# A change to a kernel

A Trainium2 kernel in raw Bass. Each change is traced through the code before it is run; then its result is given, and at the end why.

## The inputs

From the reference program:

~~~python
D_MODEL = 1024
BATCH = 1
SEQ = 256
DEPTH = 2
RMS_EPS = 1e-6
D_FF = 2816
SSD_WIDTH = D_MODEL
SSD_HEADDIM = 64
SSD_HEADS = SSD_WIDTH // SSD_HEADDIM
SSD_GROUPS = 2
SSD_HPG = SSD_HEADS // SSD_GROUPS
SSD_STATE = 128
SSD_CONV = 5
SSD_CHUNK = 128
SSD_XBC = SSD_WIDTH + 2 * SSD_GROUPS * SSD_STATE
MLA_HEADS = 8
MLA_Q_LORA = D_MODEL // 4
MLA_KV_LORA = D_MODEL // 8
MLA_NOPE = 64
MLA_ROPE = 32
MLA_QK = MLA_NOPE + MLA_ROPE
MLA_V = 64
MLA_WIDTH = MLA_HEADS * MLA_V
ROPE_BASE = 10000.0
ATTN_BLOCK = 128
CONV_WIDTH = D_MODEL // 2
CONV_GROUPS = 8
CONV_K = 3
D_MIX = SSD_WIDTH + MLA_WIDTH + CONV_WIDTH
IN_SIZES = (SSD_WIDTH, SSD_XBC, 2 * SSD_HEADS, MLA_Q_LORA, MLA_KV_LORA, MLA_ROPE, CONV_WIDTH, CONV_WIDTH, CONV_WIDTH)
D_IN = SSD_WIDTH + SSD_XBC + 2 * SSD_HEADS + MLA_Q_LORA + MLA_KV_LORA + MLA_ROPE + 3 * CONV_WIDTH
A_HEADS = 8
A_HEAD_DIM = 64
A_V_DIM = 2 * A_HEAD_DIM
A_WIDTH = A_HEADS * A_V_DIM
B_HEADS = 8
B_QK_DIM = 64
B_V_DIM = 128
CHUNK = 64
def setup_inputs(seed=0):
    out = dict(first_inputs(seed))
    for name, value in second_inputs(seed + 1).items():
        if name != "x":
            out[name + "_2"] = value
    return out
def setup_inputs(seed=0):
    import zlib
    import numpy as np
    out = dict(_drawn_inputs(seed))
    spreads = {}
    factors = {'mla_q_head_norm': 2.903,
     'norm_g_2': 7.29,
     'q_norm_g_2': 8.0,
     'k_norm_g_2': 8.0,
     'lambda_qk_2': 4.959,
     'attn_norm_g_2': 8.0,
     'conv_b_2': 31.373,
     'igate_b_2': 64.0,
     'mlstm_norm_g_2': 8.0}
    for name, (base, spread) in spreads.items():
        noise = np.random.default_rng([zlib.crc32(name.encode()), seed]).standard_normal(out[name].shape)
        drawn = base * np.exp(spread * noise) if base else spread * noise
        out[name] = __import__('jax').numpy.asarray(drawn.astype(out[name].dtype))
    for name, factor in factors.items():
        out[name] = (out[name] * factor).astype(out[name].dtype)
    return out
~~~

## The kernel

This version passes the check below. Parts that the changes do not touch are left out, as marked.

~~~python
from contextlib import ExitStack
import concourse.bass as bass
import numpy as np
from concourse import mybir
F32 = mybir.dt.float32
F32R = mybir.dt.float32r
I32 = mybir.dt.int32
ALU = mybir.AluOpType
ACT = mybir.ActivationFunctionType
AX = mybir.AxisListType
D = 1024
S = 256
FF = 2816
L = 2
EPS = 1e-6
# ... lines 16 to 32 left out
def offsets(items):
    at, out = 0, {}
# ... lines 35 to 39 left out
COL_AT, NCOL = offsets(COLS)
ROW_AT, NROW = offsets(ROWS)
# ... lines 42 to 70 left out
class Queues:
# ... lines 72 to 86 left out
    def _add(self, s, waits):
        todo = list(waits)
        while todo:
# ... lines 90 to 124 left out
class Program:
    def __init__(self, nc, ctx, io, stages, plan=None):
# ... lines 127 to 129 left out
        self.plan = [] if plan is None else plan
        self.taken = self.sent = self.split = 0
        self.raw_free = [None] * NRAW
        self.split_free = [None] * NSPLIT
        self.blocks = {}
        at = 0
        self.w_at = []
# ... lines 137 to 143 stand in the diff
        self.bank_free = [None] * 8
        self.nstage = 0
        self.allocate()
    def P(self, f, *w):
        return self.q.put("pe", f, *w)
    def V(self, f, *w):
        return self.q.put("dve", f, *w)
    def A(self, f, *w):
        return self.q.put("act", f, *w)
    def G(self, f, *w):
        return self.q.put("pool", f, *w)
# ... lines 155 to 161 left out
    def arena(self, name, shape, at, dt=F32, base=None):
# ... lines 163 to 165 left out
        off = (self.arena0 if base is None else base) + at
        assert off + n <= self.nc.sbuf_usable_end, (name, off + n - self.nc.sbuf_usable_end)
        return self.nc.alloc_sbuf_tensor_at(name, shape, dt, offset=off), at + (n + 31) // 32 * 32
    def allocate(self):
# ... lines 170 to 174 left out
        self.XTH = self.fixed("XTH", [128, 8, S], F32R)
        self.XTL = self.fixed("XTL", [128, 8, S], F32R)
# ... lines 177 to 190 left out
        self.EYE, self.LE, self.GE, self.LT, self.GT, self.BLK64, self.NEG, self.ONE = (
# ... lines 192 to 194 left out
        self.PS = [self.ctx.enter_context(self.nc.psum_tensor(f"bank{i}", [128, 512], F32)) for i in range(8)]
        mk = lambda n, s, a, dt=F32, base=None: self.arena(n, s, a, dt, base)
        self.FR, a = mk("FR", [128, 11264], 0, F32R)
        self.SG, a = mk("SG", [128, 2, 2, 512], a)
        self.H, a = mk("H", [128, 2, 2, 512], a)
        self.QTQ, _ = mk("QTQ", [96, 8, S], 0)
        self.QTK, _ = mk("QTK", [96, 8, S], 16384)
        m = 32768
        self.XBG, m = mk("XBG", [128, 2, 4, 260], m)
        self.XC, m = mk("XC", [128, 12, S], m)
        p1 = m
        self.SM, m = mk("SM", [128, 2, 448], m)
# ... lines 207 to 212 left out
        self.DA, m = mk("DA", [128, 2, 2, 128], m)
        self.DT, m = mk("DT", [128, 2, 32], m)
        self.SPT, m = mk("SPT", [128, 7, 64], m)
        self.EX, m = mk("EX", [128, 128], m)
        self.RBC, m = mk("RBC", [128, 2, S], m)
        self.LBH, m = mk("LBH", [128, 512], m, F32R)
        p4 = m
        self.CH, m = mk("CHC", [128, 4, S], m)
        self.PR, m = mk("PR", [128, 4, 258], m)
        self.CW, m = mk("CW", [128, 4, S], m)
# ... lines 223 to 252 left out
        self.BC, h = mk("BC", [128, 8, S], h)
# ... lines 254 to 265 left out
        self.RBC2, h = mk("RBC2", [128, 2, S], h)
        self.SQ, _ = mk("SQ", [128, 2, D], 0, base=self.xn_at)
    def col(self, name, l, i=0, n=1):
        at = COL_AT[name, l] + i
        return self.COL[:, at:at + n]
    def row(self, name, l, n):
        at = ROW_AT[name, l]
        return self.ROW[:, at:at + n]
# ... lines 274 to 279 left out
    def ahead(self):
# ... lines 281 to 283 left out
        while self.split < min(n, self.taken + NSPLIT):
            while self.sent < min(n, self.split + NRAW):
                j = self.sent
                _, _, _, nk, _, w = self.plan[j]
                at, size = self.w_at[j], nk * w
                src = self.io["WALL"][at:at + 128 * size].rearrange("(p n) -> p n", p=128)
                dst = self.RAW[:, j % NRAW, 0:size]
                self.blocks[j] = self.q.dma("sp", f"w{j % NRAW}", lambda e, d=dst, s=src: e.dma_start(d, s),
# ... lines 292 to 298 left out
            a = self.A(lambda e, hi=hi, raw=raw: e.activation(hi, raw, ACT.Copy), landed, self.split_free[j % NSPLIT])
            b = self.V(lambda e, hi=hi, lo=lo, raw=raw: e.tensor_tensor(lo, raw, hi.bitcast(F32), ALU.subtract),
# ... lines 301 to 309 left out
        self.ahead()
        nk, w = what[3], what[5]
        v = lambda t: t[:, j % NSPLIT, 0:nk * w].rearrange("p (k n) -> p k n", k=nk)
        return v(self.WH), v(self.WL), self.blocks.pop((j, "s"), None)
    def used(self, step):
        self.split_free[self.taken % NSPLIT] = step
        self.taken += 1
# ... lines 317 to 323 stand in the diff
    def free(self, banks, *steps):
        for x in (banks if isinstance(banks, (list, tuple)) else [banks]):
            self.bank_free[x] = list(steps)
    def run(self, gen):
        while True:
            try:
                next(gen)
                self.work()
            except StopIteration as e:
                return e.value
    def fill(self, n):
        while n and self.side:
            try:
                next(self.side[0])
                self.work()
                n -= 1
            except StopIteration:
                self.side.pop(0)
        if not self.side:
            self.work()
    def work(self):
        while self.back:
            try:
                return next(self.back[0])
            except StopIteration:
                self.back.pop(0)
    def settle(self):
        while self.back:
            self.work()
    def drain(self):
        while self.side:
            self.fill(1)
    def mm(self, out, lhs, rhs, start, stop, *w):
        return self.P(lambda e: e.matmul(out, lhs, rhs, start=start, stop=stop, skip_group_check=True), *w)
    def tr(self, out, in_, rows, *w):
        return self.P(lambda e: e.transpose(out, in_, self.EYE[0:rows, 0:rows]), *w)
    def lin(self, name, l, c0, w, xh, xl, ks, step, ready):
        b = self.pair()
        for k0 in ks[::step]:
            hi, lo, made = self.take(name, l, k0, step, c0, w)
            for kk in range(step):
                k = k0 + kk
                for t in range(2):
                    o = self.PS[b[t]][:, 0:w]
                    s = slice(128 * t, 128 * t + 128)
                    st = k == ks[0]
                    self.mm(o, xh[:, k, s], hi[:, kk, :], st, False, made, ready(k), self.bank_free[b[t]] if st else None)
                    self.mm(o, xl[:, k, s], hi[:, kk, :], False, False)
# ... lines 372 to 378 stand in the diff
        b = self.pair()
        for k0 in range(0, 8, 2):
            hi, lo, made = self.take(name, l, k0, 2, c0, 512)
            for kk in range(2):
                k = k0 + kk
                for c in range(4):
                    o = self.PS[b[c // 2]][:, 256 * (c % 2):256 * (c % 2) + 256]
                    f = slice(128 * c, 128 * c + 128)
                    st = k == 0 and c % 2 == 0
                    self.mm(o, hi[:, kk, f], self.XTH[:, k, :], st, False, made, self.xt[k],
                            self.bank_free[b[c // 2]] if st else None)
                    self.mm(o, hi[:, kk, f], self.XTL[:, k, :], False, False)
# ... lines 391 to 397 stand in the diff
        return self.G(lambda e: e.tensor_tensor(out, out, self.HM[:, 0:n], ALU.pow), a)
    def split_T(self, bank, cols, hi, lo, scales, *w):
        n = len(scales)
        width = cols // n
        last = []
        for i, g in enumerate(scales):
            p = self.PS[bank][:, i * width:(i + 1) * width]
            h, x = hi[:, i * width:(i + 1) * width], lo[:, i * width:(i + 1) * width]
            if g is None:
                a = self.A(lambda e, h=h, p=p: e.activation(h, p, ACT.Copy), *w)
            else:
                a = self.A(lambda e, h=h, p=p, g=g: e.activation(h, p, ACT.Copy, scale=g), *w)
            last.append((a, h, x, p, g))
        end = []
        for i, (a, h, x, p, g) in enumerate(last):
            aw = last[-1][0]
            if g is None:
                end.append(self.V(lambda e, h=h, x=x, p=p: e.tensor_tensor(x, p, h.bitcast(F32), ALU.subtract), aw))
            else:
                end.append(self.V(lambda e, h=h, x=x, p=p, g=g: e.scalar_tensor_tensor(
                    x, p, g, h.bitcast(F32), ALU.mult, ALU.subtract), aw))
        self.free(bank, end[-1])
        return [last[-1][0], end[-1]]
    def to_T(self, src, nchunk, hi, lo, gains, ready):
        done = []
        for c in range(0, nchunk, 2):
            b = self.tbank()
            m = min(2, nchunk - c)
            for i in range(m):
                for t in range(2):
                    s = self.tr(self.PS[b][:, 256 * i + 128 * t:256 * i + 128 * t + 128],
                                src[:, t, 128 * (c + i):128 * (c + i) + 128], 128, ready[t], self.bank_free[b])
            h = hi[:, c:c + m, :].rearrange("p c s -> p (c s)")
            x = lo[:, c:c + m, :].rearrange("p c s -> p (c s)")
            done.append(self.split_T(b, 256 * m, h, x, gains[c:c + m], s))
        return [d for d in done for d in d]
    def new_x(self, n, ready):
# ... lines 435 to 442 left out
        at = 8 * self.nstage
        for c in range(4 * n, 4 * n + 4, 2):
            d = self.to_T2(c, [self.col(name, st[1], c), self.col(name, st[1], c + 1)], ready)
            self.xt[c] = self.xt[c + 1] = d
        for t in range(2):
            o = self.SS[:, at + 2 * t + n:at + 2 * t + n + 1]
            self.x_sq.append(self.A(lambda e, o=o, t=t, n=n: e.activation(
                self.JUNK[:, :], self.X[:, t, 512 * n:512 * n + 512], ACT.Square, accum_out=o), ready[t], self.x_sq[-1:]))
        if n == 1:
            r = self.SS[:, at + 4:at + 6]
            i = self.SS[:, at:at + 4].rearrange("p (t n) -> p t n", t=2)
            v = self.V(lambda e, r=r, i=i: e.tensor_tensor(r, i[:, :, 0], i[:, :, 1], ALU.add), self.x_sq)
            self.rstd = r
            self.rstd_ready = self.power(r, r, 1.0 / D, EPS, -0.5, v)
            self.x_sq = self.x_sq[-1:]
    def to_T2(self, c, gains, ready):
        b = self.tbank()
        for i in range(2):
            for t in range(2):
                s = self.tr(self.PS[b][:, 256 * i + 128 * t:256 * i + 128 * t + 128],
                            self.X[:, t, 128 * (c + i):128 * (c + i) + 128], 128, ready[t], self.bank_free[b])
# ... lines 464 to 466 left out
    def rstd_rows(self, dst):
        tb = self.tbank()
        v = []
        for t in range(2):
            v.append(self.V(lambda e, t=t, r=self.rstd: e.tensor_scalar(
                dst[:, 1, 128 * t:128 * t + 128], self.EYE, r[:, t:t + 1], None, ALU.mult), self.rstd_ready))
        for t in range(2):
            s = self.mm(self.PS[tb][:, 128 * t:128 * t + 128], self.ONE, dst[:, 1, 128 * t:128 * t + 128], t == 0, True,
                        v, self.bank_free[tb])
        a = self.A(lambda e: e.activation(dst[:, 0, :], self.PS[tb][:, 0:256], ACT.Copy), s)
        self.free(tb, a)
        return self.A(lambda e: e.activation(dst[:, 1, :], dst[:, 0, :], ACT.Square), a)
# ... lines 479 to 490 left out
    def ffn(self, l, which):
# ... lines 492 to 495 left out
        done = {}
# ... lines 497 to 529 left out
    def softplus(self, x, out, T, n, *w):
        c = [T[:, i, 0:n] for i in range(5)]
        m = self.V(lambda e: e.scalar_tensor_tensor(c[0], x, -1.0, x, ALU.mult, ALU.max), *w)
        e_ = self.A(lambda e: e.activation(c[1], c[0], ACT.Exp, scale=-1.0), m)
        yield
        v = self.V(lambda e: e.tensor_scalar(c[2], c[1], 2.0, None, ALU.add), e_)
        v = self.V(lambda e: e.reciprocal(c[2], c[2]), v)
        v = self.V(lambda e: e.tensor_tensor(c[3], c[1], c[2], ALU.mult), v)
        v = self.V(lambda e: e.tensor_tensor(c[2], c[3], c[3], ALU.mult), v)
        v = self.V(lambda e: e.tensor_scalar(c[4], c[2], 1.0 / 17, None, ALU.mult), v)
        yield
        for k in range(7, 0, -1):
            if k == 3:
                yield
            v = self.V(lambda e, k=k: e.scalar_tensor_tensor(c[4], c[4], 1.0 / (2 * k + 1), c[2], ALU.add, ALU.mult), v)
        v = self.V(lambda e: e.scalar_tensor_tensor(c[4], c[4], 1.0, c[3], ALU.add, ALU.mult), v)
        v = self.V(lambda e: e.tensor_scalar(c[0], x, 0.0, None, ALU.max), v)
        return self.V(lambda e: e.scalar_tensor_tensor(out, c[4], 2.0, c[0], ALU.mult, ALU.add), v)
    def rope_tables(self):
        s = self.sb_pos
        T = self.XN
# ... lines 551 to 565 left out
        for which, shift in ((0, np.pi / 2), (1, 0.0)):
            k = T[:, 0, 128:224]
            r = T[:, 0, 256:352]
            v = self.V(lambda e, s=shift: e.tensor_scalar(k, ang, 1 / two_pi, s / two_pi, ALU.mult, ALU.add), v)
            v = self.V(lambda e: e.tensor_scalar(k, k, 12582912.0, -12582912.0, ALU.add, ALU.add), v)
            v = self.V(lambda e: e.scalar_tensor_tensor(r, k, -parts[0], ang, ALU.mult, ALU.add), v)
            for c in parts[1:]:
                v = self.V(lambda e, c=c: e.scalar_tensor_tensor(r, k, -c, r, ALU.mult, ALU.add), v)
            yield
            v = self.V(lambda e, s=shift: e.tensor_scalar(r, r, float(s), HALF, ALU.add, ALU.min), v)
# ... lines 576 to 580 left out
    def setup(self):
# ... lines 582 to 600 left out
        self.back.append(self.rope_tables())
# ... lines 602 to 606 left out
    def head_norm(self, src, sq, n, width, *w):
        st = self.stat(n)
        a = self.A(lambda e: e.activation(sq, src, ACT.Square), *w)
        v = self.V(lambda e: e.tensor_reduce(st, sq.rearrange("p (n w) -> p n w", n=n), AX.X, ALU.add), a)
        return st, self.power(st, st, 1.0 / width, EPS, -0.5, v)
    def mix(self, l):
        q = self.q
# ... lines 614 to 621 stand in the diff
        b, m = self.run(self.lin_x("w_in", l, 2560, 448))
        sm = []
        for t in range(2):
# ... lines 625 to 630 stand in the diff
            b, m = yield from self.lin_feat("w_in", l, c0)
# ... lines 632 to 642 stand in the diff
                src = self.XBG[:, i, c, :]
                w = lambda tap, ch=ch: self.col("ssd_conv_w", l, 12 * tap + ch)
                v = self.V(lambda e, o=o, src=src, w=w, ch=ch: e.tensor_scalar(
                    o, src[:, 0:256], w(0), self.col("ssd_conv_b", l, ch), ALU.mult, ALU.add), ev)
                for tap in range(1, 5):
# ... lines 648 to 657 stand in the diff
            r2 = self.RBC[:, 1, :].unsqueeze(1).to_broadcast([128, 2, S])
            ch = []
            for h in range(2):
                v = self.V(lambda e, h=h, b=b: e.tensor_tensor(
                    self.CH[:, 2 * h:2 * h + 2, :], self.PS[b[h]][:, :].rearrange("p (c s) -> p c s", c=2), r2, ALU.mult), m, rbc)
                self.free(b[h], v)
                ch.append(v)
            b, m = yield from self.lin_feat("w_in", l, 4032)
            pr = []
            for h in range(2):
                v = self.V(lambda e, h=h, b=b: e.tensor_tensor(
                    self.PR[:, 2 * h:2 * h + 2, 1:257], self.PS[b[h]][:, :].rearrange("p (c s) -> p c s", c=2),
# ... lines 670 to 676 stand in the diff
                v = self.V(lambda e, o=o, c=c, w=w: e.tensor_scalar(o, self.PR[:, c, 0:256], w(0), None, ALU.mult), pr)
# ... lines 678 to 693 stand in the diff
                b, m = yield from self.lin_x("w_in", l, 512 * n)
                for t in range(2):
                    a = self.A(lambda e, t=t, n=n, b=b: e.activation(
                        self.ZS[:, t, 512 * n:512 * n + 512], self.PS[b[t]][:, :], ACT.Silu, scale=rs[:, t:t + 1]), m, rsr)
# ... lines 698 to 703 stand in the diff
            a1 = self.A(lambda e, t=t, s1=s1: e.activation(self.QK[:, t, 0:3, :].rearrange("p a b -> p (a b)")[:, 0:256],
                                                     self.SM[:, t, 32:288], ACT.Square, accum_out=s1), sm)
            a2 = self.A(lambda e, t=t, s2=s2: e.activation(self.QK[:, t, 3:5, :].rearrange("p a b -> p (a b)")[:, 0:128],
                                                     self.SM[:, t, 288:416], ACT.Square, accum_out=s2), sm)
            r1 = self.power(s1, s1, 1.0 / 256, EPS, -0.5, a1)
            r2 = self.power(s2, s2, 1.0 / 128, EPS, -0.5, a2)
# ... lines 710 to 716 stand in the diff
        lat = self.to_T(src, 3, lh, ll, [self.col("mla_q_norm", l, 0), self.col("mla_q_norm", l, 1),
                                         self.col("mla_kv_norm", l)], rq)
        self.fill(1)
        qk_w = []
        for c0, w in ((0, 512), (512, 256)):
            b, m = self.run(self.lin("mla_w_uq", l, c0, w, lh, ll, [0, 1], 2, lambda k: lat))
            for t in range(2):
                a = self.A(lambda e, t=t, b=b, c0=c0, w=w: e.activation(
                    self.QK[:, t, 0:8, :].rearrange("p a b -> p (a b)")[:, c0:c0 + w], self.PS[b[t]][:, 0:w], ACT.Copy), m)
# ... lines 726 to 728 left out
        for n in range(2):
            b, m = self.run(self.lin("mla_w_ukv", l, 512 * n, 512, lh2, ll2, [0], 1, lambda k: lat))
            for t in range(2):
                p = self.PS[b[t]][:, :].rearrange("p (h x) -> p h x", h=4)
                self.A(lambda e, t=t, n=n, p=p: e.activation(self.QK[:, t, 8 + 4 * n:12 + 4 * n, 0:64], p[:, :, 0:64], ACT.Copy), m)
                a = self.A(lambda e, t=t, n=n, p=p: e.activation(
                    self.MV[:, t, 256 * n:256 * n + 256].rearrange("p (h x) -> p h x", h=4), p[:, :, 64:128], ACT.Copy), m)
                self.free(b[t], a)
                qk_w.append(a)
        for t in range(2):
            qk_w.append(self.G(lambda e, t=t: e.tensor_copy(
                self.QK[:, t, 8:16, 64:96], self.SM[:, t, 416:448].unsqueeze(1).to_broadcast([128, 8, 32])), sm))
        qk_ready = []
        for t in range(2):
# ... lines 743 to 745 left out
            a = self.A(lambda e, flat=flat, sq=sq: e.activation(sq, flat, ACT.Square), qk_w, qk_ready)
            self.fill(1)
            v = self.V(lambda e, st=st, sq=sq: e.tensor_reduce(st, sq.rearrange("p (n w) -> p n w", n=16), AX.X, ALU.add), a)
            r = self.power(st, st, 1.0 / 96, EPS, -0.5, v)
            self.fill(1)
            v = self.V(lambda e, t=t, st=st: e.tensor_tensor(self.QK[:, t, :, :], self.QK[:, t, :, :],
                                                  st.unsqueeze(2).to_broadcast([128, 16, 96]), ALU.mult), r)
            for i, nm in ((0, "mla_q_head_norm"), (8, "mla_k_head_norm")):
                v = self.V(lambda e, t=t, i=i, nm=nm: e.tensor_tensor(
                    self.QK[:, t, i:i + 8, :], self.QK[:, t, i:i + 8, :],
                    self.row(nm, l, 96).unsqueeze(1).to_broadcast([128, 8, 96]), ALU.mult), v)
            self.fill(1)
            cos = self.ROPE[:, t, 0:16].unsqueeze(1).to_broadcast([128, 16, 16])
            sin = self.ROPE[:, t, 48:64].unsqueeze(1).to_broadcast([128, 16, 16])
            x1, x2 = self.QK[:, t, :, 64:80], self.QK[:, t, :, 80:96]
            v = self.rotate(x1, x2, cos, sin, [self.XN[:, t, 256 * i:256 * i + 256].rearrange("p (a b) -> p a b", a=16)
# ... lines 762 to 781 stand in the diff
                for t in range(2):
                    s = self.tr(self.PS[b][0:96, 256 * i + 128 * t:256 * i + 128 * t + 128],
                                self.QK[:, t, g + i, :], 128, qk_ready, self.bank_free[b])
            o = (self.QTQ, self.QTK)[g // 8][:, g % 8:g % 8 + 2, :]
            a = self.A(lambda e, o=o, b=b: e.activation(o.rearrange("p a s -> p (a s)"), self.PS[b][0:96, :], ACT.Copy), s)
            self.free(b, a)
            qt.append(a)
# ... lines 789 to 802 stand in the diff
            mx = self.stat(2)
            v = self.V(lambda e, b=b, mx=mx: e.tensor_reduce(
                mx, self.PS[b][:, :].rearrange("p (t k) -> p t k", t=2), AX.X, ALU.max), s)
            v = self.V(lambda e, mx=mx: e.tensor_scalar(mx, mx, -SC, None, ALU.mult), v)
            i = h % 2
            for t in range(2):
                a = self.A(lambda e, t=t, b=b, mx=mx, i=i, h=h: e.activation(
                    self.MP[:, i, t, :], self.PS[b][:, 256 * t:256 * t + 256], ACT.Exp, bias=mx[:, t:t + 1], scale=SC,
# ... lines 811 to 813 left out
        def flip(h):
            i = h % 2
            tb = self.tbank()
            for t in range(2):
                for kt in range(2):
                    s = self.tr(self.PS[tb][:, 256 * kt + 128 * t:256 * kt + 128 * t + 128],
                                self.MP[:, i, t, 128 * kt:128 * kt + 128], 128, state[h], self.bank_free[tb])
# ... lines 821 to 825 left out
        def values(h):
            i = h % 2
            for t in range(2):
                for kt in range(2):
                    s = self.mm(self.PS[2 + t][:, 64 * h:64 * h + 64], self.MPT[:, i, kt, 128 * t:128 * t + 128],
# ... lines 831 to 834 left out
        for h in range(10):
# ... lines 836 to 839 left out
            self.fill(1)
            if 1 <= h < 9:
                flip(h - 1)
            self.fill(1)
        r = self.V(lambda e: e.reciprocal(sums, sums), state.get("x"), q.last("act"))
        mo = []
        for t in range(2):
            v = self.V(lambda e, t=t: e.tensor_tensor(
                self.MO[:, t, :].rearrange("p (h x) -> p h x", h=8), self.PS[2 + t][:, :].rearrange("p (h x) -> p h x", h=8),
                sums[:, 8 * t:8 * t + 8].unsqueeze(2).to_broadcast([128, 8, 64]), ALU.mult), r, s)
            self.free(2 + t, v)
            st, r2 = self.head_norm(self.MO[:, t, :], self.XN[:, 0, 512 * t:512 * t + 512], 8, 64, v)
            self.fill(1)
            v = self.V(lambda e, t=t, st=st: e.tensor_tensor(
# ... lines 854 to 886 stand in the diff
        for dst, src, i in ((self.RB[64:128, :], self.io["SELC"][0], 1), (self.LBH[0:64, :], self.io["LBC"][0], 2)):
            rbz.append(q.dma("pool", f"s{i}", lambda e, dst=dst, src=src: e.dma_start(dst, src), last))
        tb = self.tbank()
        for t in range(2):
            for d in range(2):
                s = self.mm(self.PS[tb][:, 256 * t + 128 * d:256 * t + 128 * d + 128], self.DA[:, t, d, :],
                            (self.LE, self.GE)[d], t == 0 and d == 0, True, self.bank_free[tb], da)
        ps = self.PS[tb]
        a1 = self.A(lambda e: e.activation(self.LBH[64:128, :], ps[64:128, :], ACT.Copy), s, rbz)
        a2 = self.A(lambda e: e.activation(self.RB[0:64, 0:512], ps[0:64, :], ACT.Copy), s)
        v1 = self.V(lambda e: e.tensor_tensor(self.AC[32:64, :], ps[32:64, :], self.RB[32:64, 0:512].bitcast(F32), ALU.subtract), a2)
        v0 = self.V(lambda e: e.tensor_copy(self.AC[0:32, :], self.RB[0:32, 0:512].bitcast(F32)), v1)
        v2 = self.V(lambda e: e.tensor_tensor(self.LBH[96:128, :], ps[96:128, :], self.LBH[96:128, :].bitcast(F32), ALU.subtract), a1, v0)
        self.free(tb, v2)
        ac, lb = [v0, v1], [a1, v2]
        tb = self.tbank()
        for t in range(2):
            for d in range(2):
                at = 64 * t + 32 * d
                s = self.mm(self.PS[tb][:, at:at + 16], (self.LE, self.GE)[d], self.DA[:, t, d, 0:16],
                            t == 0 and d == 0, True, self.bank_free[tb])
                s = self.mm(self.PS[tb][:, at + 16:at + 32], (self.GT, self.LT)[d], self.DA[:, t, d, 0:16], False, True)
        ex = self.A(lambda e, tb=tb: e.activation(self.EX[:, :], self.PS[tb][:, 0:128], ACT.Exp), s)
        self.free(tb, ex)
        xs_ready = [[], []]
        for t in range(2):
            for c in range(0, 8, 4):
                tb = self.tbank()
                for i in range(4):
                    s = self.tr(self.PS[tb][:, 128 * i:128 * i + 128], self.XC[:, c + i, 128 * t:128 * t + 128], 128,
                                self.xc, self.bank_free[tb])
                a = self.A(lambda e, t=t, c=c, tb=tb: e.activation(self.XS[:, t, 128 * c:128 * c + 512], self.PS[tb][:, :], ACT.Copy), s)
                self.free(tb, a)
                xs_ready[t].append(a)
        tb = self.tbank()
        for t in range(2):
            for g in range(2):
                s = self.tr(self.PS[tb][:, 256 * t + 128 * g:256 * t + 128 * g + 128],
                            self.XC[:, 8 + g, 128 * t:128 * t + 128], 128, self.xc, self.bank_free[tb])
        btk = self.A(lambda e, tb=tb: e.activation(self.BTK[:, :, :].rearrange("p t n -> p (t n)"), self.PS[tb][:, :], ACT.Copy), s)
        self.free(tb, btk)
        tb = self.tbank()
        for t in range(2):
            for g in range(2):
                ts = slice(128 * t, 128 * t + 128)
                s = self.mm(self.PS[tb][:, 256 * t + 128 * g:256 * t + 128 * g + 128], self.XC[:, 8 + g, ts],
                            self.XC[:, 10 + g, ts], t == 0 and g == 0, True, self.bank_free[tb])
        cb = []
        for d, msk in ((0, self.LE), (1, self.GE)):
            cb.append(self.V(lambda e, d=d, msk=msk, tb=tb: e.tensor_tensor(
                self.CBM[:, d, :, :, :].rearrange("p t g s -> p (t g) s"), self.PS[tb][:, :].rearrange("p (a s) -> p a s", a=4),
                msk.unsqueeze(1).to_broadcast([128, 4, 128]), ALU.mult), s))
        self.free(tb, cb[-1])
        out_pair = {}
        def wout(n):
            ks = [12, 13, 14, 15, 8, 9, 10, 11] + list(range(8))
            b = self.pair()
            for k0 in ks[::2]:
                hi, lo, made = self.take("w_out", l, k0, 2, 512 * n, 512)
                for k in (k0, k0 + 1):
                    for t in range(2):
                        o = self.PS[b[t]][:, :]
                        s = slice(128 * t, 128 * t + 128)
                        self.mm(o, mh[:, k, s], hi[:, k - k0, :], k == 12, False, made, y_done[k],
                                self.bank_free[b[t]] if k == 12 else None)
                        self.mm(o, ml[:, k, s], hi[:, k - k0, :], False, False)
# ... lines 953 to 959 stand in the diff
            return self.G(lambda e: e.tensor_tensor(
                self.XD[:, d, :].rearrange("p (h x) -> p h x", h=16), self.XS[:, t, :].rearrange("p (h x) -> p h x", h=16),
                self.DT[:, t, 16 * d:16 * d + 16].unsqueeze(2).to_broadcast([128, 16, 64]), ALU.mult), *w)
        rb_step = {}
        rb_read = [None] * 4
        def seg_rows(n):
            k, hq = n // 4, n % 4
            rb_step[n] = self.G(lambda e: e.tensor_tensor(
                self.RB[0:64, 512 * hq:512 * hq + 512].rearrange("p (h s) -> p h s", h=4),
                self.SEL[0:64, 512 * hq:512 * hq + 512].rearrange("p (h s) -> p h s", h=4),
                self.AC[0:64, 128 * k:128 * k + 128].unsqueeze(1).to_broadcast([64, 4, 128]), ALU.mult),
# ... lines 971 to 976 left out
        for d, t in ((1, 1), (0, 0)):
            x_ = xd(t, d, xs_ready)
            at = 64 * t + 32 * d + 16
            g_ = self.G(lambda e, d=d, at=at: e.tensor_tensor(
                self.XDD[:, :].rearrange("p (h x) -> p h x", h=16), self.XD[:, d, :].rearrange("p (h x) -> p h x", h=16),
                self.EX[:, at:at + 16].unsqueeze(2).to_broadcast([128, 16, 64]), ALU.mult), x_, ex, prev)
            for g in range(2):
                b = 2 + g
                s = self.mm(self.PS[b][:, :], self.BTK[:, t, 128 * g:128 * g + 128], self.XDD[:, 512 * g:512 * g + 512],
                            True, True, g_, btk, self.bank_free[b])
                prev = s
                a = self.A(lambda e, d=d, g=g, b=b: e.activation(self.STT[:, d, 512 * g:512 * g + 512], self.PS[b][:, :], ACT.Copy), s)
# ... lines 989 to 998 left out
        def seg(n):
            k, hq = n // 4, n % 4
            t, d, i, b = k // 2, k % 2, n % 4, 2 + n % 2
            s = self.mm(self.PS[b][:, :], self.LBH[:, 128 * k:128 * k + 128], self.RB[:, 512 * hq:512 * hq + 512],
                        True, True, rb_step[n], lb, rbz, self.bank_free[b])
# ... lines 1004 to 1007 left out
            if n % 2:
                v = self.A(lambda e, e_=e_, b=b: e.activation(e_, self.PS[b][:, :], ACT.Relu, scale=-1.0), s, et_free[i])
# ... lines 1010 to 1014 left out
            a = self.A(lambda e, e_=e_, sg=sg: e.activation(e_, e_, ACT.Exp, scale=sg), v)
            g = hq // 2
            made[n] = self.V(lambda e, e_=e_, d=d, t=t, g=g: e.tensor_tensor(
                e_.rearrange("p (h s) -> p h s", h=4), e_.rearrange("p (h s) -> p h s", h=4),
                self.CBM[:, d, t, g, :].unsqueeze(1).to_broadcast([128, 4, 128]), ALU.mult), a, cb)
        def apply(n):
# ... lines 1021 to 1024 left out
            for hh in range(4):
                h = 4 * hq + hh
                s = self.mm(self.PS[g][:, 64 * (h % 8):64 * (h % 8) + 64], e_[:, 128 * hh:128 * hh + 128],
# ... lines 1028 to 1032 left out
        def finish(t):
            nonlocal yt_free
            d = 1 - t
            at = 64 * t + 32 * d
# ... lines 1037 to 1078 left out
        self.tset = [6, 7]
# ... lines 1080 to 1083 left out
        self.pairs = [(0, 1), (2, 3)]
        self.add_x(lambda n: w0 if n == 0 else wout(1), 1.0)
        self.pairs = [(0, 1), (2, 3), (4, 5)]
# ... lines 1087 to 1094 left out
    def flip_x(self, src, c0, c1, hi, lo, gains, ready, *w):
        done = []
# ... lines 1097 to 1107 left out
    def hyb(self, l):
# ... lines 1109 to 1114 left out
        for dst, src, i in ((self.RB2[64:128, :], self.io["SELC"][1], 1), (self.LBM[0:64, :], self.io["LBC"][1][:, 0:256], 2)):
# ... lines 1116 to 1120 left out
        self.pairs = [(4, 5), (6, 7)]
        self.tset = [3]
# ... lines 1123 to 1132 left out
        rbc = self.rstd_rows(self.RBC2)
# ... lines 1134 to 1146 left out
        def bqk(g, c0):
            b, m = yield from self.lin_feat("w_in_2", l, c0)
            rb = self.RBC2[:, 0, :].unsqueeze(1).to_broadcast([128, 2, S])
            ev = []
# ... lines 1151 to 1157 left out
        def conv(g, ev):
            for c in range(4 * g, 4 * g + 4):
                w = lambda tap, c=c: self.col("conv_w_2", l, 8 * tap + c)
                v = self.V(lambda e, c=c, w=w: e.tensor_scalar(self.BC[:, c, :], self.BX[:, c, 0:256], w(0),
                                                               self.col("conv_b_2", l, c), ALU.mult, ALU.add), ev)
                for tap in (1, 2, 3):
                    v = self.V(lambda e, c=c, w=w, tap=tap: e.scalar_tensor_tensor(
                        self.BC[:, c, :], self.BX[:, c, tap:tap + 256], w(tap), self.BC[:, c, :], ALU.mult, ALU.add), v)
                cv.append(v)
                yield
            if g == 1:
                for i in range(2):
                    o = self.BC[:, 4 * i:4 * i + 4, :]
                    bc.append(self.A(lambda e, o=o: e.activation(o, o, ACT.Silu), cv))
        cv = []
        def chain():
# ... lines 1174 to 1208 left out
            rb = []
# ... lines 1210 to 1225 left out
        ev = [[], []]
# ... lines 1227 to 1239 left out
        def qk_post(j):
            nm = ("q_norm_g_2", "k_norm_g_2")[j]
            rd = []
            for t in range(2):
                src = qh[j][:, t, :]
# ... lines 1245 to 1362 left out
        self.side = [qk_lin(0), qk_lin(1), gate(2048, self.VA, ACT.Copy, va, got), bos(),
                     gate(8208, self.GA, ACT.Sigmoid, ga, heads_done), gate(3072, self.AZ, ACT.Silu, az, qd[1]), bz(),
                     gate(9232, self.GB, ACT.Sigmoid, gb, heads_done), wb()]
# ... lines 1366 to 1371 left out
        def num(h, i, v):
            for t in range(2):
                o = self.PS[2][:, 130 * t:130 * t + 129]
                for st in range(t + 1):
                    at = 128 * t if st == 0 else 256
# ... lines 1377 to 1384 left out
        for h in range(8):
            i = 2 * (h % 2)
            lo_, c = 64 * (h % 2), h // 2
            for st in range(2):
                at, t0, w = (0, 0, 256) if st == 0 else (256, 128, 128)
                s2 = self.mm(self.PS[1][:, at:at + w], self.LBM[:, 128 * st:128 * st + 128],
                             self.RB2[:, 256 * h + t0:256 * h + t0 + w], st == 0, st == 1, seg_ready, ld, self.bank_free[1])
            for st in range(2):
                at, t0, w = (0, 0, 256) if st == 0 else (256, 128, 128)
# ... lines 1394 to 1454 left out
        for h in range(8):
# ... lines 1456 to 1465 left out
            sm = self.stat(4)
# ... lines 1467 to 1472 left out
            for r in range(2):
                for t, c0, c1 in ((0, 0, 128), (1, 128, 384)):
                    a1 = self.A(lambda e, r=r, t=t, c0=c0, c1=c1, i=i, mx=mx, sm=sm: e.activation(
                        self.PA[:, i, r, c0:c1], self.PS[r][:, c0:c1], ACT.Exp, bias=mx[:, 3 * r + t:3 * r + t + 1],
                        scale=0.125, accum_out=sm[:, 2 * t + r:2 * t + r + 1]), v, pf)
# ... lines 1478 to 1513 left out
        self.drain()
        self.settle()
        self.tset = [0, 1, 2, 3]
# ... lines 1517 to 1535 left out
        self.pairs = [(0, 1), (2, 3), (4, 5)]
        self.tset = [6, 7]
# ... lines 1538 to 1555 left out
def dram(nc, arrays):
    io = {n: nc.dram_tensor(f"in_{n}_dram", a.shape, mybir.dt.from_np(a.dtype), kind="ExternalInput").ap()
          for n, a in arrays.items()}
    io["out"] = nc.dram_tensor("out_0_dram", (1, S, D), F32, kind="ExternalOutput").ap()
# ... lines 1560 to 1599 left out
~~~

## The check

Each version is built for the chip and then run in the instruction-level simulator with its race detector on. The run must end, and the outputs must be finite and agree with the reference within bounds. A version can fail by a data race, a semaphore race, a deadlock, NaN or inf, wrong values, a read of memory that it has not written, or a refusal by the build. The simulator fills memory that was never written with NaN and refuses most reads of bytes that still belong to an earlier tile. The race detector takes semaphore waits and drains, with what follows from them, as order. Queue order serves between TensorE's matmuls and transposes, except in the row-tile case below; on another engine it does not order a compute instruction's write after an earlier compute instruction's read, whatever the distance. It also counts as data races, when nothing orders them, two engines on one PSUM bank and 32-partition quadrant, reads included; two matmuls from different row tiles of one tiling mode into one bank and quadrant; and two Pool instructions in which different Q7 cores both read or both write the same 16 partitions, the cores being counted from each operand's start partition. A wait on an engine's compute instruction covers its earlier compute instructions. Most reads of SBUF or PSUM bytes last written under another tensor's name are refused, padding included.

## Change 1, to the kernel above

~~~diff
--- before.py
+++ after.py
@@ -137,7 +137,7 @@
         for b in self.plan:
             self.w_at.append(at)
             at += 128 * b[3] * b[5]
-        self.side, self.back = [], []
+        self.side, self.back, self.held = [], [], []
         self.pairs = [(0, 1), (2, 3), (4, 5)]
         self.tset = [6, 7]
         self.npair = self.ntr = self.stat_at = 0
@@ -317,7 +317,14 @@
         self.ahead()
     def pair(self):
         self.npair += 1
-        return self.pairs[self.npair % len(self.pairs)]
+        while self.pairs[self.npair % len(self.pairs)] in self.held:
+            self.npair += 1
+        b = self.pairs[self.npair % len(self.pairs)]
+        self.held.append(b)
+        return b
+    def done(self, b, m):
+        self.held.remove(b)
+        return b, m
     def tbank(self):
         self.ntr += 1
         return self.tset[self.ntr % len(self.tset)]
@@ -372,7 +379,7 @@
                     m = self.mm(o, xh[:, k, s], lo[:, kk, :], False, k == ks[-1])
             self.used(m)
             yield
-        return b, m
+        return self.done(b, m)
     def lin_x(self, name, l, c0, w=512):
         return self.lin(name, l, c0, w, self.XTH, self.XTL, list(range(8)), 2, lambda k: self.xt[k])
     def lin_feat(self, name, l, c0):
@@ -391,7 +398,7 @@
                     m = self.mm(o, lo[:, kk, f], self.XTH[:, k, :], False, k == 7)
             self.used(m)
             yield
-        return b, m
+        return self.done(b, m)
     def power(self, out, in_, scale, bias, expo, *w):
         n = out.shape[1]
         a = self.V(lambda e: e.tensor_scalar(out, in_, scale, bias, ALU.mult, ALU.add), *w)
@@ -614,8 +621,8 @@
         self.settle()
         xt_last = self.barrier()
         rs, rsr = self.rstd, self.rstd_ready
-        rbc = self.rstd_rows(self.RBC)
-        self.pairs = [(4, 5), (2, 3)]
+        self.pairs = [(4, 5), (6, 7)]
+        self.tset = [0, 1]
         pads = [self.V(lambda e, i=i: e.memset(self.XBG[:, i, :, :], 0.0)) for i in range(2)]
         pads.append(self.V(lambda e: e.memset(self.DA[:, :, :, :], 0.0)))
         pads.append(self.V(lambda e: e.memset(self.PR[:, :, :], 0.0)))
@@ -625,6 +632,7 @@
             sm.append(self.A(lambda e, t=t, b=b: e.activation(self.SM[:, t, :], self.PS[b[t]][:, 0:448], ACT.Copy,
                                                               scale=rs[:, t:t + 1]), m, rsr))
             self.free(b[t], sm[t])
+        rbc = self.rstd_rows(self.RBC)
         conv_free = [None, None]
         self.xc = []
         def xbc(g, c0):
@@ -632,11 +640,17 @@
             i = g % 2
             ev = []
             rb = self.RBC[:, 0, :].unsqueeze(1).to_broadcast([128, 2, S])
+            while g == 2 and not conved:
+                self.work()
             for h in range(2):
                 ev.append(self.V(lambda e, h=h, b=b: e.tensor_tensor(
                     self.XBG[:, i, 2 * h:2 * h + 2, 2:258],
                     self.PS[b[h]][:, :].rearrange("p (c s) -> p c s", c=2), rb, ALU.mult), m, conv_free[i], pads, rbc))
                 self.free(b[h], ev[h])
+            self.back.append(conv(g, ev))
+        conved = []
+        def conv(g, ev):
+            i = g % 2
             for c in range(4):
                 ch = 4 * g + c
                 o = self.XC[:, ch, :]
@@ -648,10 +662,12 @@
                     v = self.V(lambda e, o=o, src=src, w=w, tap=tap: e.scalar_tensor_tensor(
                         o, src[:, tap:tap + 256], w(tap), o, ALU.mult, ALU.add), v)
                 conv_free[i] = v
-                if c < 3:
-                    yield
-            o = self.XC[:, 4 * g:4 * g + 4, :]
-            self.xc.append(self.A(lambda e, o=o: e.activation(o, o, ACT.Silu), v))
+                yield
+            conved.append(v)
+            if g == 2:
+                for i in range(3):
+                    o = self.XC[:, 4 * i:4 * i + 4, :]
+                    self.xc.append(self.A(lambda e, o=o: e.activation(o, o, ACT.Silu), conved))
         yc = []
         def gated():
             b, m = yield from self.lin_feat("w_in", l, 3008)
@@ -670,7 +686,18 @@
                     self.CH[:, 2 * h:2 * h + 2, :], ALU.mult), m, ch, pads)
                 self.free(b[h], v)
                 pr.append(v)
-            cv = []
+            self.back.append(conv2(pr))
+            b, m = yield from self.lin_feat("w_in", l, 3520)
+            while not cv:
+                self.work()
+            for h in range(2):
+                w_ = self.CW[:, 2 * h:2 * h + 2, :].rearrange("p c s -> p (c s)")
+                y = self.V(lambda e, h=h, b=b, w_=w_: e.tensor_tensor(w_, self.PS[b[h]][:, :], w_, ALU.mult), m, cv)
+                self.free(b[h], y)
+                yc.append(y)
+            self.back.append(conv_norm())
+        cv = []
+        def conv2(pr):
             for c in range(4):
                 w = lambda tap, c=c: self.col("conv_w", l, 4 * tap + c)
                 o = self.CW[:, c, :]
@@ -678,16 +705,38 @@
                 for tap in (1, 2):
                     v = self.V(lambda e, o=o, c=c, w=w, tap=tap: e.scalar_tensor_tensor(
                         o, self.PR[:, c, tap:tap + 256], w(tap), o, ALU.mult, ALU.add), v)
-                if c % 2:
-                    yield
+                yield
             rb = self.RBC[:, 0, :].unsqueeze(1).to_broadcast([128, 4, S])
-            v = self.G(lambda e: e.tensor_tensor(self.CW[:, :, :], self.CW[:, :, :], rb, ALU.mult), v)
-            b, m = yield from self.lin_feat("w_in", l, 3520)
+            cv.append(self.G(lambda e: e.tensor_tensor(self.CW[:, :, :], self.CW[:, :, :], rb, ALU.mult), v))
+        def conv_norm():
+            sqc = self.A(lambda e: e.activation(self.CH[:, :, :], self.CW[:, :, :], ACT.Square), yc)
+            cr = []
+            yield
             for h in range(2):
+                tb = self.tbank()
+                s = self.mm(self.PS[tb][:, :], self.BLK64, self.CH[:, 2 * h:2 * h + 2, :].rearrange("p c s -> p (c s)"),
+                            True, True, sqc, self.bank_free[tb])
+                o = self.PR[:, :, :].rearrange("p c s -> p (c s)")[:, 512 * h:512 * h + 512]
+                a = self.A(lambda e, o=o, tb=tb: e.activation(o, self.PS[tb][:, :], ACT.Copy, scale=1.0 / 64, bias=EPS), s, yc)
+                self.free(tb, a)
+                a = self.A(lambda e, o=o: e.activation(o, o, ACT.Sqrt), a)
+                yield
+                v = self.V(lambda e, o=o: e.reciprocal(o, o), a)
                 w_ = self.CW[:, 2 * h:2 * h + 2, :].rearrange("p c s -> p (c s)")
-                y = self.V(lambda e, h=h, b=b, w_=w_: e.tensor_tensor(w_, self.PS[b[h]][:, :], w_, ALU.mult), m, v)
-                self.free(b[h], y)
-                yc.append(y)
+                v = self.V(lambda e, o=o, w_=w_: e.tensor_tensor(w_, w_, o, ALU.mult), v)
+                cr.append(v)
+                yield
+            for c in range(4):
+                g = self.col("conv_out_norm", l, c)
+                a = self.A(lambda e, c=c, g=g: e.activation(mh[:, 12 + c, :], self.CW[:, c, :], ACT.Copy, scale=g), cr)
+                v = self.V(lambda e, c=c, g=g: e.scalar_tensor_tensor(
+                    ml[:, 12 + c, :], self.CW[:, c, :], g, mh[:, 12 + c, :].bitcast(F32), ALU.mult, ALU.subtract), a)
+                y_done[12 + c] = [a, v]
+                yield
+        mh = self.FR[:, 0:4096].rearrange("p (c s) -> p c s", s=S)
+        ml = self.FR[:, 4096:8192].rearrange("p (c s) -> p c s", s=S)
+        y_done = {}
+        qt = []
         zs = [[], []]
         def z():
             for n in range(2):
@@ -698,6 +747,21 @@
                     self.free(b[t], a)
                     zs[t].append(a)
         self.side = [xbc(0, 1024), xbc(1, 1536), xbc(2, 2048), gated(), z()]
+        da = []
+        def decay():
+            v = self.V(lambda e: e.tensor_tensor(
+                self.SPT[:, 6, :].rearrange("p (t n) -> p t n", t=2), self.SM[:, :, 0:32],
+                self.row("ssd_dt_bias", l, 32).unsqueeze(1).to_broadcast([128, 2, 32]), ALU.add), sm)
+            dt = yield from self.softplus(self.SPT[:, 6, :], self.DT[:, :, :].rearrange("p t n -> p (t n)"), self.SPT, 64, v)
+            ea = self.A(lambda e: e.activation(self.SPT[:, 5, 0:32], self.row("ssd_a_log", l, 32), ACT.Exp))
+            for d in range(2):
+                src = self.DT[:, :, 16 * d:16 * d + 16]
+                a_ = self.SPT[:, 5, 16 * d:16 * d + 16].unsqueeze(1).to_broadcast([128, 2, 16])
+                v = self.V(lambda e, d=d, src=src, a_=a_: e.tensor_tensor(self.DA[:, :, d, 64:80], src, a_, ALU.mult), dt, ea, pads)
+                for at, sgn in ((96, 1.0), (0, -1.0), (32, -1.0)):
+                    da.append(self.V(lambda e, d=d, at=at, sgn=sgn: e.tensor_scalar(
+                        self.DA[:, :, d, at:at + 16], self.DA[:, :, d, 64:80], sgn, None, ALU.mult), v))
+        self.back.append(decay())
         rq = []
         for t in range(2):
             s1, s2 = self.stat(1), self.stat(1)
@@ -710,7 +774,7 @@
             v1 = self.V(lambda e, t=t, s1=s1: e.tensor_scalar(self.MP[:, t, 0, :], self.SM[:, t, 32:288], s1, None, ALU.mult), r1)
             v2 = self.V(lambda e, t=t, s2=s2: e.tensor_scalar(self.MP[:, t, 1, 0:128], self.SM[:, t, 288:416], s2, None, ALU.mult), r2)
             rq.append([v1, v2])
-        self.fill(4)
+        self.fill(3)
         lh = self.FR[:, 0:768].rearrange("p (c s) -> p c s", s=S)
         ll = self.FR[:, 768:1536].rearrange("p (c s) -> p c s", s=S)
         src = self.MP[:, :, :, :].rearrange("p t a s -> p t (a s)")
@@ -762,20 +826,7 @@
                                                for i in range(4)], v)
             self.fill(1)
             qk_ready.append(v)
-        v = self.V(lambda e: e.tensor_tensor(
-            self.SPT[:, 6, :].rearrange("p (t n) -> p t n", t=2), self.SM[:, :, 0:32],
-            self.row("ssd_dt_bias", l, 32).unsqueeze(1).to_broadcast([128, 2, 32]), ALU.add), sm)
-        dt = self.run(self.softplus(self.SPT[:, 6, :], self.DT[:, :, :].rearrange("p t n -> p (t n)"), self.SPT, 64, v))
-        ea = self.A(lambda e: e.activation(self.SPT[:, 5, 0:32], self.row("ssd_a_log", l, 32), ACT.Exp))
-        da = []
-        for d in range(2):
-            src = self.DT[:, :, 16 * d:16 * d + 16]
-            a_ = self.SPT[:, 5, 16 * d:16 * d + 16].unsqueeze(1).to_broadcast([128, 2, 16])
-            v = self.V(lambda e, d=d, src=src, a_=a_: e.tensor_tensor(self.DA[:, :, d, 64:80], src, a_, ALU.mult), dt, ea, pads)
-            for at, sgn in ((96, 1.0), (0, -1.0), (32, -1.0)):
-                da.append(self.V(lambda e, d=d, at=at, sgn=sgn: e.tensor_scalar(
-                    self.DA[:, :, d, at:at + 16], self.DA[:, :, d, 64:80], sgn, None, ALU.mult), v))
-        qt = []
+        self.fill(2)
         for g in range(0, 16, 2):
             b = self.tbank()
             for i in range(2):
@@ -789,14 +840,14 @@
             if g % 4:
                 self.fill(1)
         SC = 96 ** -0.5
-        self.pairs = [(4, 5)]
+        self.tset = [1]
         pt_free = [None, None]
         mp_free = [None, None]
         sums = self.stat(16)
         obw = [self.bank_free[2], self.bank_free[3]]
         state = {}
         def scores(h):
-            b = h % 2
+            b = 0
             for t in range(2):
                 s = self.mm(self.PS[b][:, 256 * t:256 * t + 256], self.QTQ[:, h, 128 * t:128 * t + 128],
                             self.QTK[:, h, :], t == 0, t == 1, qt, self.bank_free[b])
@@ -854,33 +905,11 @@
                 self.MO[:, t, :].rearrange("p (h x) -> p h x", h=8), self.MO[:, t, :].rearrange("p (h x) -> p h x", h=8),
                 st.unsqueeze(2).to_broadcast([128, 8, 64]), ALU.mult), r2)
             mo.append(v)
-        mh = self.FR[:, 0:4096].rearrange("p (c s) -> p c s", s=S)
-        ml = self.FR[:, 4096:8192].rearrange("p (c s) -> p c s", s=S)
-        y_done = {}
         d_ = self.to_T(self.MO, 4, mh[:, 8:12, :], ml[:, 8:12, :], [self.col("mla_out_norm", l, c) for c in range(4)], mo)
         for c in range(8, 12):
             y_done[c] = d_
-        self.drain()
-        sqc = self.A(lambda e: e.activation(self.CH[:, :, :], self.CW[:, :, :], ACT.Square), yc)
-        cr = []
-        for h in range(2):
-            tb = self.tbank()
-            s = self.mm(self.PS[tb][:, :], self.BLK64, self.CH[:, 2 * h:2 * h + 2, :].rearrange("p c s -> p (c s)"),
-                        True, True, sqc, self.bank_free[tb])
-            o = self.PR[:, :, :].rearrange("p c s -> p (c s)")[:, 512 * h:512 * h + 512]
-            a = self.A(lambda e, o=o, tb=tb: e.activation(o, self.PS[tb][:, :], ACT.Copy, scale=1.0 / 64, bias=EPS), s, yc)
-            self.free(tb, a)
-            a = self.A(lambda e, o=o: e.activation(o, o, ACT.Sqrt), a)
-            v = self.V(lambda e, o=o: e.reciprocal(o, o), a)
-            w_ = self.CW[:, 2 * h:2 * h + 2, :].rearrange("p c s -> p (c s)")
-            v = self.V(lambda e, o=o, w_=w_: e.tensor_tensor(w_, w_, o, ALU.mult), v)
-            cr.append(v)
-        for c in range(4):
-            g = self.col("conv_out_norm", l, c)
-            a = self.A(lambda e, c=c, g=g: e.activation(mh[:, 12 + c, :], self.CW[:, c, :], ACT.Copy, scale=g), cr)
-            v = self.V(lambda e, c=c, g=g: e.scalar_tensor_tensor(
-                ml[:, 12 + c, :], self.CW[:, c, :], g, mh[:, 12 + c, :].bitcast(F32), ALU.mult, ALU.subtract), a)
-            y_done[12 + c] = [a, v]
+        while len(yc) < 2 or len(self.side) > 1 or self.back:
+            self.fill(1)
         last = self.barrier()
         ld = [q.dma("act", "s0", lambda e: e.dma_start(self.SEL[:, :], self.io["SELC"][0]), last)]
         rbz = []
@@ -953,7 +982,9 @@
                         m = self.mm(o, mh[:, k, s], lo[:, k - k0, :], False, k == 7)
                 self.used(m)
                 yield
-            return b, m
+            return self.done(b, m)
+        self.drain()
+        self.settle()
         self.pairs = [(4, 5)]
         w0 = wout(0)
         def xd(t, d, *w):
~~~

### Trace

1. The diff in order:
- `held` list.
- `pair()` skips held pairs. `done()` releases one, called from `lin`, `lin_feat` and `wout`.
- In `mix`: pairs (4,5),(6,7) and tset [0,1]. `rstd_rows(self.RBC)` comes after SM.
- `xbc` hands its convolution to `conv` on `self.back`. `gated` hands off to `conv2` and `conv_norm`. The `mh`, `ml`, `y_done` and `qt` definitions move up.
- `decay` becomes a back generator.
- `fill(4)` becomes `fill(3)`, and `fill(2)` is added.
- In attention: tset [1], scores in bank 0.
- A while loop replaces `drain` before the barrier. `drain` and `settle` come before `w0`.

2. Can `pair()` spin for ever? `fill` drives only `side[0]`, so at most one side generator holds a pair. `self.run(...)` calls only `work()`, and no printed back generator calls `pair()`. With `(4, 5)` held by a paused `xbc`, `mla_w_uq` takes `(6, 7)`, and `return self.done(b, m)` releases it. After `drain()`, held is empty, so `self.pairs = [(4, 5)]` with a lazy `w0` gets its pair. In `add_x`, `w0` may still hold (4,5) while `pairs` changes; `held.remove(b)` works on the value. Callers of `pair()` in omitted parts of `ffn` or `hyb` are unseen; every printed caller releases.

3. Is a pair released before its banks are evacuated? In `xbc`, `lin_feat` returns, then `while g == 2 and not conved: self.work()` may run, then the two V reads and `self.free(b[h], ev[h])`. No yield lies between, and `work` reaches only `decay` and `conv`, which touch no pair. `gated` has the same shape with `while not cv`. No other group can enter those banks unwaited.

4. Do those loops end? `back` is FIFO: decay, conv(0), conv(1). At g=2, `conved` fills when conv(0) finishes its fourth channel. conv2 is appended before its loop and ends by appending to `cv`. No back generator calls `work`, so nothing re-enters itself. Both end.

5. XBG slot reuse. g=0 uses slot 0, g=1 slot 1, g=2 slot 0. The g=2 write waits `conv_free[i]`, set by conv(0)'s last tap, since `conved` being nonempty means conv(0) is over. For g=1, `conv_free[1]` is None and `pads` covers the memset. The conv reads wait `ev`, both halves. The Silu over XC waits all three entries of `conved`, and `i` reassigned there is used no more. Ordered.

6. RBC. `rstd_rows` takes a bank from [0,1]. V writes row 1, PE reads it, A copies into row 0, and Square overwrites row 1 after `a`, which followed the matmul. `xbc` and `gated` wait `rbc`. The Pool product in `conv2` reads row 0 with wait `v`; that chain runs through `pr` and `ch`, and `ch` waits `rbc`. Closed transitively.

7. `conv_norm` against its buffers. The Square writes CH after `yc`; CH was last read by the `pr` products, earlier DVE steps than `yc`. The copy into PR waits `s, yc`; conv2's PR reads precede the Pool step in `cv`, for which `yc` waits. CW is rewritten by V after `reciprocal`, which waits an ACT step later than `sqc`, so Square's read is finished. PR flattened has 1032 columns and 1024 are used. Every hand-off between ACT and DVE carries its step.

8. Does the earlier `mh[:, 12+c]` write hit live attention data? Row c of `mh` is 1024 bytes, so rows 12–15 are bytes 12288–16383 of the arena; in `ml`, starting at 16384, they are 28672–32767. QTQ is 0–8191 and QTK 16384–24575. `lh` and `ll` end at column 1536, byte 6143. XBG starts at 32768. The ranges are disjoint, and the later readers use the name FR too. `lh2`, `ll2` are defined in omitted lines. Earlier-stage FR readers lie behind `xt_last = self.barrier()`.

9. `decay`. SM is waited by `sm`; `pads` covers DA's memset; `ea` writes row 5 of SPT while softplus uses rows 0–4 and 6. DA, DT and SPT have their own places in the `m` chain and DA's zeros already had to live through attention. The loop on `self.back` completes `da` before the matmuls on DA, which wait `da`. It holds.

10. Banks in attention. Query/key transposes alternate banks 0 and 1 and free each. Then scores use 0, flip, `conv_norm` and `to_T` use 1, values use 2 and 3, and side work uses 4–7. `conv_norm` takes its bank, multiplies, copies and frees with no yield, so a flip cannot slip inside. Score h+1 waits `self.bank_free[0]`; the release stands in omitted lines 811–813, where the previous alternation also required it for h+2. The mx reduction and Exp are chained by `v`. The PSUM page's bank-collision rule is met, since any two engines on one bank are joined by a wait.

11. Values accumulate in banks 2 and 3, which side lins no longer use at all; before, (2,3) was shared. `obw` holds the state left before the stage barrier. Safe.

12. After the barrier, tset stays [1]. XS, BTK and CBM steps take bank 1 in turn, each waiting `bank_free[1]`. Is bank 1 contested in `apply`, which writes `self.PS[g]` with g 0 or 1? Whether `finish` calls `tbank` stands in omitted lines. If it does, transposes wait `bank_free[1]` and apply's start would wait likewise; nothing printed shows a conflict.

13. The pre-barrier loop: `len(yc) < 2 or len(self.side) > 1 or self.back`. It stops with at most z() left, so all `xc`, `da` and `y_done[12..15]` exist. If z runs out, `fill` still calls `work`. z then reads XTH, XTL and rs; it writes ZS, whose place is omitted but which already had to survive the barrier. `drain()` finishes z before pairs shrink, and `w0` waits banks 4 and 5 through `bank_free`. `zs` is filled before later use.

14. Weight order: `take` follows a plan recorded from the same generators, and all choices depend on Python state alone, so order repeats. Queue order cannot cycle, since each wait names an already emitted step.

15. Weighing: no fault found in printed lines. The riskiest new access is the early write of `mh`/`ml` rows 12–15 beside QTQ and QTK, closed by `mk("QTK", [96, 8, S], 16384)` and the byte ranges. The remaining risk is bank 1 as the transpose bank in unseen `finish` code and unseen `pair()` callers. The forecast is a pass.

Verdict before the run: it passes the check (chance of passing: 77 in 100).

### Result

The version passed the check.

## Why change 1 passed

A near version failed with a data race:

~~~text
PsumBankConflict: PSUM bank conflict (core 0): DVE READ(bank4) and the earlier Activation READ(bank4) both use PSUM bank 4, partitions 0-31, and nothing orders them: the earlier instruction is Activation instruction #173 and engine DVE is only synchronized with Activation instructions through #171.
Prior Instruction I-15483 : ACT Activation out=[dt.float32@MV_71_set+256:[[1024, 128], [1, 256]]] in=[dt.float32@bank4_set+64:[[512, 128], [128, 4], [1, 64]], 0, 1, 0] func=ActivationFunctionType.Copy  update:S[done_act]++1
[cut]
~~~

From that version to this one:

~~~diff
--- before.py
+++ after.py
@@ -138,5 +138,5 @@
             self.w_at.append(at)
             at += 128 * b[3] * b[5]
-        self.side, self.back = [], []
+        self.side, self.back, self.held = [], [], []
         self.pairs = [(0, 1), (2, 3), (4, 5)]
         self.tset = [6, 7]
@@ -318,5 +318,12 @@
     def pair(self):
         self.npair += 1
-        return self.pairs[self.npair % len(self.pairs)]
+        while self.pairs[self.npair % len(self.pairs)] in self.held:
+            self.npair += 1
+        b = self.pairs[self.npair % len(self.pairs)]
+        self.held.append(b)
+        return b
+    def done(self, b, m):
+        self.held.remove(b)
+        return b, m
     def tbank(self):
         self.ntr += 1
@@ -373,5 +380,5 @@
             self.used(m)
             yield
-        return b, m
+        return self.done(b, m)
     def lin_x(self, name, l, c0, w=512):
         return self.lin(name, l, c0, w, self.XTH, self.XTL, list(range(8)), 2, lambda k: self.xt[k])
@@ -392,5 +399,5 @@
             self.used(m)
             yield
-        return b, m
+        return self.done(b, m)
     def power(self, out, in_, scale, bias, expo, *w):
         n = out.shape[1]
@@ -976,5 +983,5 @@
                 self.used(m)
                 yield
-            return b, m
+            return self.done(b, m)
         self.drain()
         self.settle()
~~~

The easiest place to break is a projection group that `fill` leaves paused. `self.fill(3)` and the later `self.fill(1)` run the four blocks of `xbc(0, 1024)`; its generator then stands at the last `yield` of `lin_feat`, its result still in PSUM. `self.run(self.lin("mla_w_uq", ...))` and `mla_w_ukv` call `pair()` meanwhile, and only two pairs exist. `bank_free` cannot protect the result, because the paused group records its release only when it evacuates. `while self.pairs[self.npair % len(self.pairs)] in self.held` does: the MLA groups keep to the other pair until `done` releases this one. After `done`, the evacuations are emitted before any further `yield`.

The near version lacks `held` and rotates blindly. Its message shows an Activation copy into `MV` out of bank4 (offset 256, so the `n` = 1, `t` = 0 copy of `mla_w_ukv`), followed by an unordered DVE read of bank4. That read is likely the `xbc` evacuation, which waits for its own matmul `m` and not for that copy; the message does not print it. The MLA group would also have overwritten the paused result (not run to a value check).

The rule, from the message and the PSUM page: two engines on one bank and quadrant must be ordered, reads included.

The trace in hindsight. The forecast was right. Steps 2 and 3 decided it: a paused `xbc` holds `(4, 5)`, the MLA projections take `(6, 7)`, and the pair is released with no yield before evacuation. Step 15 nevertheless ranked the early `mh`/`ml` rows as riskiest; the near run points to the paused pair. Recounted: rows 12–15 occupy bytes 12288–16383 and 28672–32767, QTQ 0–8191, QTK 16384–24575, and PR has 1032 columns. Steps 2, 8, 10, 12 and 13 rested partly on left-out lines: other `pair()` callers, `lh2`, the scores release, `apply` and `finish`, and the place of ZS. The pass settles those doubts for this build in the simulator, not for the chip.

To carry over. When generators that accumulate in PSUM can be paused while other groups pick banks from a rotation, check that the pick skips every bank whose result is not yet evacuated. A free list written only at evacuation does not show a paused owner.
